# A change to a kernel

A Trainium2 kernel in raw Bass for eight cores. Each change is traced through the code before it is run; then its result is given, and at the end why.

## The inputs

From the reference program:

~~~python
D_MODEL = 1024
BATCH = 4
SEQ = 8192
DEPTH = 1
N_META = 16
ATT_HEAD_DIM = 128
ATT_HEADS = D_MODEL // ATT_HEAD_DIM
ATT_WIDTH = ATT_HEADS * ATT_HEAD_DIM
LRU_WIDTH = D_MODEL
LRU_BLOCK_DIM = 64
LRU_BLOCKS = LRU_WIDTH // LRU_BLOCK_DIM
MIX_WIDTH = ATT_WIDTH + LRU_WIDTH
IN_WIDTH = 4 * ATT_WIDTH + 2 * LRU_WIDTH
CONV_WIDTH = 4
LRU_C = 8.0
Q_BLOCK = 128
RMS_EPS = 1e-6
def setup_inputs(seed: int = 0) -> dict:
    key = jax.random.key(seed)
    ks = jax.random.split(key, 16)
    f32 = jnp.float32
    x = jax.random.normal(ks[0], (BATCH, SEQ, D_MODEL), f32)
    meta_tokens = jax.random.normal(ks[1], (N_META, D_MODEL), f32)
    pre_g = 1.0 + 0.02 * jax.random.normal(ks[2], (DEPTH, D_MODEL), f32)
    post_g = 1.0 + 0.02 * jax.random.normal(ks[3], (DEPTH, D_MODEL), f32)
    w_in = jax.random.normal(ks[4], (DEPTH, D_MODEL, IN_WIDTH), f32) * D_MODEL ** -0.5
    w_out = jax.random.normal(ks[5], (DEPTH, MIX_WIDTH, D_MODEL), f32) * MIX_WIDTH ** -0.5
    att_out_g = 1.0 + 0.02 * jax.random.normal(ks[6], (DEPTH, ATT_WIDTH), f32)
    lru_out_g = 1.0 + 0.02 * jax.random.normal(ks[7], (DEPTH, LRU_WIDTH), f32)
    conv_w = jax.random.normal(ks[8], (DEPTH, CONV_WIDTH, LRU_WIDTH), f32) * CONV_WIDTH ** -0.5
    conv_b = 0.1 * jax.random.normal(ks[9], (DEPTH, LRU_WIDTH), f32)
    gate_a_w = jax.random.normal(ks[10], (DEPTH, LRU_BLOCKS, LRU_BLOCK_DIM, LRU_BLOCK_DIM), f32) * LRU_BLOCK_DIM ** -0.5
    gate_a_b = 0.1 * jax.random.normal(ks[11], (DEPTH, LRU_WIDTH), f32)
    gate_x_w = jax.random.normal(ks[12], (DEPTH, LRU_BLOCKS, LRU_BLOCK_DIM, LRU_BLOCK_DIM), f32) * LRU_BLOCK_DIM ** -0.5
    gate_x_b = 0.1 * jax.random.normal(ks[13], (DEPTH, LRU_WIDTH), f32)
    a_c = jax.random.uniform(ks[14], (DEPTH, LRU_WIDTH), f32, 0.9, 0.999)
    a0 = a_c ** (1.0 / LRU_C)
    lru_lambda = jnp.log(a0) - jnp.log1p(-a0)
    return {"x": x, "meta_tokens": meta_tokens, "pre_g": pre_g, "post_g": post_g,
            "w_in": w_in, "w_out": w_out, "att_out_g": att_out_g, "lru_out_g": lru_out_g,
            "conv_w": conv_w, "conv_b": conv_b, "gate_a_w": gate_a_w, "gate_a_b": gate_a_b,
            "gate_x_w": gate_x_w, "gate_x_b": gate_x_b, "lru_lambda": lru_lambda}
~~~

## The kernel

This version passes the check below. Parts that the changes do not touch are left out, as marked.

~~~python
import numpy as np
import ml_dtypes
from contextlib import ExitStack
import concourse.bass as bass
import concourse.mybir as mybir
from concourse.bass_utils import run_bass_kernel_spmd
F32 = mybir.dt.float32
BF16 = mybir.dt.bfloat16
AF = mybir.ActivationFunctionType
ALU = mybir.AluOpType
D = 1024
NCH = 8
# ... lines 13 to 18 left out
def build(SEQ):
# ... lines 20 to 22 left out
    NBK = 2 * NQ + 1
    TOK = NBK * 128
    MYT = NQ * 128
    tiles = [(b0, min(4, NBK - b0)) for b0 in range(0, NBK, 4)]
    NT = len(tiles)
    nc = bass.Bass("TRN2", target_bir_lowering=False)
    pe, act, dve, pool, sp = nc.tensor, nc.scalar, nc.vector, nc.gpsimd, nc.sync
    def sem(name):
        return nc.alloc_semaphore(name=name)
    xs_d = nc.dram_tensor("xs", [TOK, D], F32, kind="ExternalInput").ap()
    win_d = nc.dram_tensor("w_in", [D, 6 * D], F32, kind="ExternalInput").ap()
    wout_d = nc.dram_tensor("w_out", [2 * D, D], F32, kind="ExternalInput").ap()
    vecs_d = nc.dram_tensor("vecs", [128, NV], F32, kind="ExternalInput").ap()
    pg_d = nc.dram_tensor("pg_bc", [128, D], F32, kind="ExternalInput").ap()
    gw_d = nc.dram_tensor("gatew", [128, 2, NCH, 128], F32, kind="ExternalInput").ap()
# ... lines 38 to 45 left out
    Ls = nc.dram_tensor("Ls", [NCH, 128, MYT], BF16).ap()
    win_v = win_d.rearrange("(c p) n -> p c n", p=128)
    wout_v = wout_d.rearrange("(c p) n -> p c n", p=128)
    Hq = nc.dram_tensor("Hq", [128, MYT], BF16).ap()
# ... lines 50 to 82 left out
    def my_blocks(b0, nb):
        return [bi for bi in range(nb) if (b0 + bi) % 2 == 0 and (b0 + bi) >= 2]
# ... lines 85 to 88 left out
    def const_sp():
        sp.dma_start(out=vecs[:], in_=vecs_d[:, :]).then_inc(s_ld0, 16)
        sp.dma_start(out=cbf[:], in_=cbf_d[:, :, :]).then_inc(s_ld0, 16)
        sp.dma_start(out=km[:], in_=km_d[:, :]).then_inc(s_ld0, 16)
        sp.dma_start(out=tm[:], in_=tm_d[:, :]).then_inc(s_ld0, 16)
# ... lines 94 to 111 left out
    const_sp()
    const_pool()
    const_act()
    const_dve()
    with ExitStack() as es:
        Wb = es.enter_context(nc.sbuf_tensor("Wb", [128, NCH, 6 * D], BF16))
        prg = es.enter_context(nc.sbuf_tensor("prg", [128, D], F32))
        GW = es.enter_context(nc.sbuf_tensor("GW", [128, 2, NCH, 128], BF16))
        Dg = es.enter_context(nc.sbuf_tensor("Dg", [128, NCH, 4, 128], BF16))
        xt = [es.enter_context(nc.sbuf_tensor(f"xt{i}", [128, D], F32)) for i in range(2)]
        ss = es.enter_context(nc.sbuf_tensor("ss", [128, 2, 3], F32))
        ub = [es.enter_context(nc.sbuf_tensor(f"ub{i}", [128, D], BF16)) for i in range(2)]
        uTs = [es.enter_context(nc.sbuf_tensor(f"uT{i}", [128, NCH, 4, 128], BF16)) for i in range(2)]
        kst = [es.enter_context(nc.sbuf_tensor(f"kst{i}", [128, 512], BF16)) for i in range(2)]
        vst = [es.enter_context(nc.sbuf_tensor(f"vst{i}", [128, 4, 128], BF16)) for i in range(2)]
        qst = [es.enter_context(nc.sbuf_tensor(f"qst{i}", [128, 256], BF16)) for i in range(2)]
        gst = [es.enter_context(nc.sbuf_tensor(f"gst{i}", [128, 256], BF16)) for i in range(2)]
        lst = [es.enter_context(nc.sbuf_tensor(f"lst{i}", [128, 256], BF16)) for i in range(2)]
        gar = es.enter_context(nc.sbuf_tensor("gar", [128, 256], F32))
        gt = es.enter_context(nc.sbuf_tensor("gt", [128, 256], F32))
        tgt = es.enter_context(nc.sbuf_tensor("tgt", [128, 256], F32))
        Gsg = es.enter_context(nc.sbuf_tensor("Gsg", [128, 5, 256], F32))
        xlb = es.enter_context(nc.sbuf_tensor("xlb", [128, NCH, 4 + 512], BF16))
        xc = es.enter_context(nc.sbuf_tensor("xc", [128, 512], F32))
        xcb = es.enter_context(nc.sbuf_tensor("xcb", [128, 512], BF16))
        trt = es.enter_context(nc.sbuf_tensor("trt", [128, 512], F32))
        tit = es.enter_context(nc.sbuf_tensor("tit", [128, 512], F32))
        tht = es.enter_context(nc.sbuf_tensor("tht", [128, 512], F32))
        At = es.enter_context(nc.sbuf_tensor("At", [128, 4, 512], F32))
        Vt = es.enter_context(nc.sbuf_tensor("Vt", [128, 4, 512], F32))
        T1 = es.enter_context(nc.sbuf_tensor("T1", [128, 4, 512], F32))
        Hc = [es.enter_context(nc.sbuf_tensor(f"Hc{i}", [128, 512], F32)) for i in range(2)]
        carry = es.enter_context(nc.sbuf_tensor("carry", [128, NCH], F32))
        hs2 = es.enter_context(nc.sbuf_tensor("hs2", [128, 256], F32))
        sqa = [es.enter_context(nc.sbuf_tensor(f"sqa{i}", [128, 256], F32)) for i in range(2)]
        sqs = es.enter_context(nc.sbuf_tensor("sqs", [128, 256], BF16))
        TP = es.enter_context(nc.psum_tensor("TP", [128, NCH, 128], BF16))
        PX = es.enter_context(nc.psum_tensor("PX", [128, 512], F32))
        PK = es.enter_context(nc.psum_tensor("PK", [128, 512], F32))
        PV = es.enter_context(nc.psum_tensor("PV", [128, 512], F32))
        PQ = es.enter_context(nc.psum_tensor("PQ", [128, 512], F32))
        PC = es.enter_context(nc.psum_tensor("PC", [128, 512], F32))
        PR = es.enter_context(nc.psum_tensor("PR", [128, 512], F32))
# ... lines 155 to 161 stand in the diff
        s_sq = sem("sqx")
        s_ms = sem("ms")
        s_rs = sem("rs")
        s_ub = sem("ub")
        s_tr = sem("tr")
        s_uT = sem("uT")
        s_px = sem("px")
        s_pq = sem("pq")
        s_pk = sem("pk")
        s_pga = sem("pga")
        s_pc = sem("pc")
        s_pv = sem("pvf")
        s_pgl = sem("pgl")
        s_pr = sem("pr")
        s_pi = sem("pi")
        s_xlb = sem("xlb")
        s_qev = sem("qev")
        s_kev = sem("kev")
        s_vev = sem("vev")
        s_ga = sem("ga")
        s_gmul = sem("gmul")
        s_tail = sem("tail")
        s_xc = sem("xc")
        s_xcb = sem("xcb")
        s_tgl = sem("tgl")
        s_gar = sem("gar")
        s_glr = sem("glr")
        s_gsg = sem("gsg")
        s_tr2 = sem("tanh_r")
        s_ti2 = sem("tanh_i")
        s_a = sem("a")
        s_th = sem("th")
        s_t1 = sem("t1")
        s_tm = sem("tmask")
        s_v2 = sem("v2")
        s_v3 = sem("v3")
        s_rt = sem("root")
        s_vb = sem("vb")
        s_scan = sem("scan")
        s_carry = sem("carry")
        s_h2 = sem("h2")
        s_hacc = sem("hacc")
        s_sqs = sem("sqs")
        s_lst = sem("lst")
        s_kst = [sem(f"kst{i}") for i in range(2)]
        s_vst = [sem(f"vst{i}") for i in range(2)]
        s_qst = [sem(f"qst{i}") for i in range(2)]
        s_gst = [sem(f"gst{i}") for i in range(2)]
        s_lout = [sem(f"lout{i}") for i in range(2)]
# ... lines 211 to 221 stand in the diff
        def v_unit(s):
            ti, cc, b0, nb, mb, QW, q0 = tile_of(s)
# ... lines 224 to 234 stand in the diff
            if len(mb) == 2:
                return t.rearrange("p (b t) -> p b t", b=4)[:, mb[0]:mb[0] + 3:2, :]
            return t[:, mb[0] * 128:(mb[0] + 1) * 128]
        def packed(t, mb):
            return t.rearrange("p (b t) -> p b t", b=2) if len(mb) == 2 else t
        def front_sp():
            def x_load(n):
                if n >= 2:
# ... lines 243 to 251 stand in the diff
                    for n in next_blocks(s, SQ_AT):
                        if n + 2 < NBK and n + 2 >= loaded:
                            x_load(n + 2)
                    sp.wait_ge(s_qev, s + 1)
                    sp.dma_start(out=Qs[cc, :, q0:q0 + QW], in_=qst[s % 2][:, :QW]).then_inc(s_qst[s % 2], 16)
                    sp.wait_ge(s_kev, s + 1)
                    sp.dma_start(out=KTs[cc, :, b0 * 128:b0 * 128 + nb * 128],
                                 in_=kst[s % 2][:, :nb * 128]).then_inc(s_kst[s % 2], 16)
                    sp.wait_ge(s_gmul, s + 1)
                    sp.dma_start(out=Gs[cc, :, q0:q0 + QW], in_=gst[s % 2][:, :QW]).then_inc(s_gst[s % 2], 16)
                    unit = v_unit(s)
                    if unit:
                        bi, half, v = unit
                        sp.wait_ge(s_vev, v + 1)
                        sp.dma_start(out=Vs.rearrange("h t d -> t h d")[(b0 + bi) * 128:(b0 + bi + 1) * 128,
                                                                        half * 4:(half + 1) * 4, :],
                                     in_=vst[v % 2][:, :, :]).then_inc(s_vst[v % 2], 16)
                p = s - 4
                if p >= 0:
                    ti, cc, b0, nb, mb, QW, q0 = tile_of(p)
                    sp.wait_ge(s_lst, p + 1)
                    sp.dma_start(out=Ls[cc, :, q0:q0 + QW], in_=lst[p % 2][:, :QW]).then_inc(s_lout[p % 2], 16)
                    if cc == NCH - 1:
# ... lines 275 to 283 stand in the diff
                t = ss[:, n % 2, :]
                pool.wait_ge(s_sq, n + 1)
                pool.tensor_scalar(out=t[:, 1:2], in0=t[:, 0:1], scalar1=1.0 / D, scalar2=EPS, op0=ALU.mult,
                                   op1=ALU.add).then_inc(s_ms, 1)
                pool.wait_ge(s_ms, n + 1)
                if n >= 2:
                    pool.wait_ge(s_ub, n - 1)
                pool.tensor_tensor(out=t[:, 2:3], in0=t[:, 1:2], in1=nhalf, op=ALU.pow).then_inc(s_rs, 1)
# ... lines 292 to 298 stand in the diff
                    ti, cc, b0, nb, mb, QW, q0 = tile_of(s)
                    TW = nb * 128
                    for n in next_blocks(s, SQ_AT):
                        norm(n)
                    pool.wait_ge(s_pc, s + 1)
                    pool.tensor_copy(out=xlb[:, cc, 1:4], in_=xlb[:, cc, TW + 1:TW + 4]).then_inc(s_tail, 1)
                p = s - 4
                if p >= 0:
                    ti, cc, b0, nb, mb, QW, q0 = tile_of(p)
                    TW = nb * 128
                    pool.wait_ge(s_scan, p + 1)
                    pool.tensor_copy(out=carry[:, cc:cc + 1], in_=Hc[p % 2][:, TW - 1:TW]).then_inc(s_carry, 1)
                    h = mine(Hc[p % 2][:, :], mb, nb)
                    if cc == 0:
                        if ti >= 2:
                            pool.wait_ge(s_sqs, ti - 1)
# ... lines 315 to 327 stand in the diff
        def front_pe():
            pe.wait_ge(s_ld0, 64)
            def transposes(n):
                pe.wait_ge(s_ub, n + 1)
                if n >= 1:
                    pe.wait_ge(s_uT, n)
# ... lines 334 to 347 stand in the diff
                        i = pe.matmul(out[:, :TW], lhsT=Wb[:, c, m + cc * 128:m + (cc + 1) * 128], rhs=rhs,
# ... lines 349 to 355 stand in the diff
                        i = pe.matmul(packed(PQ[:, :QW], mb), lhsT=Wb[:, c, m + cc * 128:m + (cc + 1) * 128], rhs=rhs,
                                      start=c == 0, stop=c == NCH - 1, skip_group_check=True)
                    return i
                if cc == 0:
                    pe.wait_ge(s_uT, b0 + nb)
                if s >= 1:
                    pe.wait_ge(s_xlb, s)
                wide(XC, PX).then_inc(s_px, 1)
                if s >= 1:
                    pe.wait_ge(s_tgl, s)
                    pe.wait_ge(s_glr, s)
                own(QC).then_inc(s_pq, 1)
                if s >= 1:
                    pe.wait_ge(s_kev, s)
                wide(KC, PK).then_inc(s_pk, 1)
                pe.wait_ge(s_qev, s + 1)
                own(AC).then_inc(s_pga, 1)
                pe.wait_ge(s_xlb, s + 1)
                if s == 0:
                    pe.wait_ge(s_zero, 9)
                    pe.wait_ge(s_dg, 32)
                    pe.wait_ge(s_gw, 16)
# ... lines 378 to 384 stand in the diff
                i.then_inc(s_pc, 1)
                unit = v_unit(s)
                if unit:
                    bi, half, v = unit
                    if ti == 0 and bi == 0:
                        pe.wait_ge(weight_group(VC, cc), 16)
                    if v >= 1:
                        pe.wait_ge(s_vev, v)
                    for c in range(NCH):
                        i = pe.matmul(PV[:, :], lhsT=uT[:, c, bi, :], rhs=Wb[:, c, VC + half * 512:VC + (half + 1) * 512],
                                      start=c == 0, stop=c == NCH - 1, skip_group_check=True)
                    i.then_inc(s_pv, 1)
                pe.wait_ge(s_ga, s + 1)
                pe.wait_ge(s_gar, s + 1)
                own(GC).then_inc(s_pgl, 1)
                for n in next_blocks(s, TR_AT):
                    transposes(n)
                pe.wait_ge(s_xcb, s + 1)
                if s >= 1:
                    pe.wait_ge(s_tr2, s)
                    pe.wait_ge(s_ti2, s)
                pe.matmul(PR[:, :TW], lhsT=GW[:, 0, cc, :], rhs=xcb[:, :TW], start=True, stop=True,
                          skip_group_check=True).then_inc(s_pr, 1)
                pe.matmul(PI[:, :TW], lhsT=GW[:, 1, cc, :], rhs=xcb[:, :TW], start=True, stop=True,
                          skip_group_check=True).then_inc(s_pi, 1)
        def front_act():
            def squares(n):
                act.wait_ge(s_x[n % 2], 16 * (n // 2 + 1))
                if n >= 2:
                    act.wait_ge(s_tr, n - 1)
                    act.wait_ge(s_rs, n - 1)
                act.activation(out=ub[n % 2][:], in_=xt[n % 2][:], func=AF.Square,
                               accum_out=ss[:, n % 2, 0:1]).then_inc(s_sq, 1)
            def evict(n):
# ... lines 419 to 431 stand in the diff
            act.wait_ge(s_der, 5)
            for s in range(NS + 1):
                if s == NS:
                    roots(NS // 4 - 1)
                    break
                ti, cc, b0, nb, mb, QW, q0 = tile_of(s)
# ... lines 438 to 444 stand in the diff
                    act.wait_ge(s_qst[s % 2], 16 * (s // 2))
                act.activation(out=qst[s % 2][:, :QW], in_=PQ[:, :QW], func=AF.Identity, scale=QSCALE).then_inc(s_qev, 1)
                act.wait_ge(s_pk, s + 1)
                if s >= 2:
                    act.wait_ge(s_kst[s % 2], 16 * (s // 2))
                act.activation(out=kst[s % 2][:, :TW], in_=PK[:, :TW], func=AF.Identity).then_inc(s_kev, 1)
                if s % 4 == 0 and s >= 4:
                    roots(s // 4 - 1)
                act.wait_ge(s_pga, s + 1)
                if s >= 1:
                    act.wait_ge(s_gmul, s)
                act.activation(out=gt[:, :QW], in_=PQ[:, :QW], func=AF.Tanh, scale=0.5).then_inc(s_ga, 1)
                act.activation(out=gar[:, :QW], in_=PQ[:, :QW], func=AF.Identity).then_inc(s_gar, 1)
                for n in next_blocks(s, SQ_AT):
                    squares(n)
                act.wait_ge(s_pgl, s + 1)
                if s >= 1:
                    act.wait_ge(s_gsg, s)
                act.activation(out=tgt[:, :QW], in_=PQ[:, :QW], func=AF.Tanh, scale=0.5).then_inc(s_tgl, 1)
                if s >= 5:
                    act.wait_ge(s_lst, s - 4)
                act.activation(out=Gsg[:, s % 5, :QW], in_=PQ[:, :QW], func=AF.Identity).then_inc(s_glr, 1)
                for n in next_blocks(s, TR_AT):
                    evict(n)
                act.wait_ge(s_pr, s + 1)
                if s >= 1:
                    act.wait_ge(s_th, s)
                act.activation(out=trt[:, :TW], in_=PR[:, :TW], func=AF.Tanh, scale=0.5, bias=hba(cc)).then_inc(s_tr2, 1)
                act.wait_ge(s_pi, s + 1)
                if s >= 1:
                    act.wait_ge(s_t1, s)
                act.activation(out=tit[:, :TW], in_=PI[:, :TW], func=AF.Tanh, scale=0.5, bias=hbx(cc)).then_inc(s_ti2, 1)
                act.wait_ge(s_tr2, s + 1)
                if s >= 4:
                    act.wait_ge(s_scan, s - 3)
                act.activation(out=At[:, s % 4, :TW], in_=trt[:, :TW], func=AF.Exp, scale=s1(cc),
                               bias=s1(cc)).then_inc(s_a, 1)
                if s >= 1:
                    act.wait_ge(s_v3, s)
                act.activation(out=tht[:, :TW], in_=trt[:, :TW], func=AF.Tanh, scale=s2(cc), bias=s2(cc)).then_inc(s_th, 1)
        def front_dve():
            def scaled(n):
                dve.wait_ge(s_rs, n + 1)
# ... lines 488 to 496 stand in the diff
                                              op0=ALU.mult).then_inc(s_dg, 1)
            for s in range(NS + 4):
                r = s - 1
                if 0 <= r < NS:
                    ti, cc, b0, nb, mb, QW, q0 = tile_of(r)
                    TW = nb * 128
                    dve.wait_ge(s_ti2, r + 1)
                    dve.wait_ge(s_xc, r + 1)
                    if r >= 4:
                        dve.wait_ge(s_vb, r - 3)
                    dve.scalar_tensor_tensor(out=T1[:, r % 4, :TW], in0=tit[:, :TW], scalar=1.0, in1=xc[:, :TW],
                                             op0=ALU.add, op1=ALU.mult).then_inc(s_t1, 1)
                    dve.wait_ge(s_a, r + 1)
                    if r >= 4:
                        dve.wait_ge(s_scan, r - 3)
                    dve.tensor_tensor(out=Vt[:, r % 4, :TW], in0=At[:, r % 4, :TW], in1=At[:, r % 4, :TW],
                                      op=ALU.mult).then_inc(s_v2, 1)
                    if ti == 0:
                        dve.wait_ge(s_t1, r + 1)
                        dve.tensor_tensor(out=T1[:, r % 4, 0:256], in0=T1[:, r % 4, 0:256], in1=tm[:, :],
                                          op=ALU.mult).then_inc(s_tm, 1)
                    dve.wait_ge(s_v2, r + 1)
                    dve.wait_ge(s_th, r + 1)
                    dve.scalar_tensor_tensor(out=Vt[:, r % 4, :TW], in0=Vt[:, r % 4, :TW], scalar=1.0, in1=tht[:, :TW],
                                             op0=ALU.add, op1=ALU.mult).then_inc(s_v3, 1)
                if s < NS:
                    ti, cc, b0, nb, mb, QW, q0 = tile_of(s)
                    TW = nb * 128
                    dve.wait_ge(s_gar, s + 1)
                    if s >= 2:
                        dve.wait_ge(s_gst[s % 2], 16 * (s // 2))
                    dve.scalar_tensor_tensor(out=gst[s % 2][:, :QW], in0=gt[:, :QW], scalar=1.0, in1=gar[:, :QW],
                                             op0=ALU.add, op1=ALU.mult).then_inc(s_gmul, 1)
                    dve.wait_ge(s_pc, s + 1)
                    if s >= 1:
                        dve.wait_ge(s_pi, s)
                    dve.tensor_scalar(out=xcb[:, :TW], in0=PC[:, :TW], scalar1=conv_b(cc), scalar2=None,
                                      op0=ALU.add).then_inc(s_xcb, 1)
                    if s >= 1:
                        dve.wait_ge(s_t1, s)
                    dve.tensor_scalar(out=xc[:, :TW], in0=PC[:, :TW], scalar1=conv_b(cc), scalar2=None,
                                      op0=ALU.add).then_inc(s_xc, 1)
                p = s - 4
                if p >= 0:
                    tip, cp, b0p, nbp, mbp, QWp, q0p = tile_of(p)
                    TWp = nbp * 128
# ... lines 543 to 549 stand in the diff
                    unit = v_unit(s)
                    if unit:
                        v = unit[2]
                        dve.wait_ge(s_pv, v + 1)
                        if v >= 2:
                            dve.wait_ge(s_vst[v % 2], 16 * (v // 2))
                        dve.tensor_copy(out=vst[v % 2][:, :, :],
                                        in_=PV[:, :].rearrange("p (h d) -> p h d", h=4)).then_inc(s_vev, 1)
# ... lines 558 to 564 stand in the diff
                        dve.wait_ge(s_h2, p - 1)
                        dve.wait_ge(s_lst, p - 1)
                    dve.tensor_tensor_scan(out=Hc[p % 2][:, :TWp], data0=At[:, p % 4, :TWp], data1=Vt[:, p % 4, :TWp],
                                           initial=carry[:, cp:cp + 1], op0=ALU.mult, op1=ALU.add).then_inc(s_scan, 1)
                if s < NS:
                    for n in next_blocks(s, SQ_AT):
                        scaled(n)
                if p >= 0:
                    dve.wait_ge(s_scan, p + 1)
                    dve.wait_ge(s_gsg, p + 1)
                    if p >= 2:
                        dve.wait_ge(s_lout[p % 2], 16 * (p // 2))
                    dve.scalar_tensor_tensor(out=packed(lst[p % 2][:, :QWp], mbp), in0=mine(Hc[p % 2][:, :], mbp, nbp),
                                             scalar=lgh(cp), in1=packed(Gsg[:, p % 5, :QWp], mbp), op0=ALU.mult,
                                             op1=ALU.mult).then_inc(s_lst, 1)
                if s < NS:
                    dve.wait_ge(s_glr, s + 1)
                    dve.scalar_tensor_tensor(out=Gsg[:, s % 5, :QW], in0=tgt[:, :QW], scalar=1.0,
                                             in1=Gsg[:, s % 5, :QW], op0=ALU.add, op1=ALU.mult).then_inc(s_gsg, 1)
        front_sp()
        front_pool()
        front_pe()
        front_act()
        front_dve()
        NV2 = 2 * NBK
        for eng in (sp, pe, act, dve, pool):
            for i in range(2):
                eng.wait_ge(s_kst[i], 16 * (NS // 2))
                eng.wait_ge(s_qst[i], 16 * (NS // 2))
                eng.wait_ge(s_gst[i], 16 * (NS // 2))
                eng.wait_ge(s_lout[i], 16 * (NS // 2))
                eng.wait_ge(s_vst[i], 16 * (NV2 // 2))
            eng.wait_ge(s_sqo, 16 * NT)
            eng.wait_ge(s_pi, NS)
            eng.wait_ge(s_th, NS)
    with ExitStack() as es:
        NCK = 3
        Kc = [[es.enter_context(nc.sbuf_tensor(f"Kc{a}{b}", [128, 1152], BF16)) for b in range(NCK)] for a in range(2)]
        Vc = [[es.enter_context(nc.sbuf_tensor(f"Vc{a}{b}", [128, 9, 128], BF16)) for b in range(NCK)] for a in range(2)]
        Qg = [[es.enter_context(nc.sbuf_tensor(f"Qg{a}{b}", [128, 512], BF16)) for b in range(2)] for a in range(2)]
        Gg = [[es.enter_context(nc.sbuf_tensor(f"Gg{a}{b}", [128, 512], BF16)) for b in range(2)] for a in range(2)]
        attg = [es.enter_context(nc.sbuf_tensor(f"attg{i}", [128, H, 512], BF16)) for i in range(2)]
        NE, NF, NXB, NL, NR, NW = 6, 2, 2, 3, 3, 3
# ... lines 608 to 616 left out
        hqb = es.enter_context(nc.sbuf_tensor("hqb", [128, MYT], BF16))
        Wo = es.enter_context(nc.sbuf_tensor("Wo", [128, 16, D], BF16))
        pg = es.enter_context(nc.sbuf_tensor("pg_s", [128, D], F32))
        lb = [es.enter_context(nc.sbuf_tensor(f"lb{i}", [128, NCH, 128], BF16)) for i in range(2)]
# ... lines 621 to 638 left out
        s_e = sem("e")
# ... lines 640 to 654 left out
        s_hq = sem("hq")
        s_pg = sem("pg")
# ... lines 657 to 676 left out
        for st in range(2):
            u = 0
            for G in range(NG):
                for h in range(st, H, 2):
                    for sb in range(4 * G + 3, -2, -1):
                        if sb % 4 == 3 and sb >= 0:
                            chunks[st].append((h, sb // 4))
                            chunk_end[st].append(None)
                        streams[st].append(dict(st=st, h=h, G=G, j0=4 * G, sb=sb, u=u, c=len(chunks[st]) - 1,
# ... lines 686 to 693 left out
        for i, it in enumerate(its):
            chunk_end[it["st"]][it["c"]] = i
            it["prod"] = i % 3 == 0 and it["sb"] > 0 and not it["diag"]
            if it["prod"]:
                prod_at.append(i)
            nprod.append(nprod[-1] + it["prod"])
            npair.append(npair[-1] + (not it["last"]))
            nrest.append(nrest[-1] + (not it["last"]))
            nend.append(nend[-1] + it["last"])
        ends = [i for i in range(n) if its[i]["last"]]
        end_of = {(its[i]["st"], its[i]["u"]): e for e, i in enumerate(ends)}
        unit_at = {(it["st"], it["u"]): it for it in its if it["first"]}
        group_at = [min(i for i in range(n) if its[i]["G"] == G) for G in range(NG)] + [n]
        LAG = 8
        NK = n + LAG + 72
        def job(k, back):
            for G in range(NG):
                t = k - back - group_at[G + 1] - LAG
                if 0 <= t < 64:
                    return G, t // 16, t // 8 % 2, t % 8
            return None
        def chunk_loads(st, c):
            return 16 * sum(2 if chunks[st][i][1] == 0 else 1 for i in range(c % NCK, c + 1, NCK))
        def att_sp():
            def chunk(st, c):
                h, m = chunks[st][c]
                b = c % NCK
                t0 = 128 + 1024 * m
                if c >= NCK:
                    sp.wait_ge(s_pv, chunk_end[st][c - NCK] + 1)
                sp.dma_start(out=Kc[st][b][:, 0:1024], in_=KTs[h, :, t0:t0 + 1024]).then_inc(s_kc[st][b], 16)
                sp.dma_start(out=Vc[st][b][:, 0:8, :].rearrange("p (s two) d -> p s (two d)", two=2),
                             in_=Vs[h, t0:t0 + 1024, :].rearrange("(s i two) d -> i s (two d)", i=128,
                                                                  two=2)).then_inc(s_vc[st][b], 16)
                if m == 0:
                    sp.dma_start(out=Kc[st][b][:, 1024:1152], in_=KTs[h, :, 0:128]).then_inc(s_kc[st][b], 16)
                    sp.dma_start(out=Vc[st][b][:, 8, :], in_=Vs[h, 0:128, :]).then_inc(s_vc[st][b], 16)
            def queries(st, u):
                it = unit_at[(st, u)]
                q0 = it["j0"] * 128
                if u >= 2:
                    sp.wait_ge(s_attg, end_of[(st, u - 2)] + 1)
                sp.dma_start(out=Qg[st][u % 2][:], in_=Qs[it["h"], :, q0:q0 + 512]).then_inc(s_qg[st][u % 2], 16)
                sp.dma_start(out=Gg[st][u % 2][:], in_=Gs[it["h"], :, q0:q0 + 512]).then_inc(s_gg[st][u % 2], 16)
            for st in range(2):
                queries(st, 0)
                chunk(st, 0)
# ... lines 741 to 749 stand in the diff
                    if it["cfirst"] and it["c"] + 2 < len(chunks[st]):
                        chunk(st, it["c"] + 2)
                    if it["sb"] == 4 * it["G"] and it["u"] >= 1 and it["u"] + 1 < NU:
                        queries(st, it["u"] + 1)
                now = job(k, -8)
                if now and now[2] == 0 and now[3] == 0:
                    j = 4 * now[0] + now[1]
                    if j >= 2:
                        sp.wait_ge(s_yl, 2 * (j - 1))
                        sp.wait_ge(s_ot, j - 1)
                    sp.dma_start(out=lb[j % 2][:, :, :],
                                 in_=Ls.rearrange("c p t -> p c t")[:, :, j * 128:(j + 1) * 128]).then_inc(s_lb[j % 2], 16)
                    sp.dma_start(out=xr[j % 2][:], in_=xs_d[(2 * j + 2) * 128:(2 * j + 3) * 128, :]).then_inc(s_xr[j % 2], 16)
                now = job(k, 8)
                if now and now[2] == 1 and now[3] == 7:
                    j = 4 * now[0] + now[1]
                    sp.wait_ge(s_ot, j + 1)
                    sp.dma_start(out=y_d[j * 128:(j + 1) * 128, :], in_=ot[j % 2][:]).then_inc(s_out[j % 2], 16)
# ... lines 768 to 773 stand in the diff
            pool.wait_ge(s_nh, 1)
            def square_sum(i):
                it = its[i]
                if not it["last"]:
                    return
                e, a = nend[i], it["G"] % 2
                pool.wait_ge(s_sqo2, e + 1)
                if it["h"] == 0:
                    if it["G"] >= 2:
                        pool.wait_ge(s_accb, it["G"] - 1)
                    pool.tensor_copy(out=acc[a][:, :], in_=sqf[e % 2][:, :]).then_inc(s_acc, 1)
                else:
                    pool.wait_ge(s_acc, e)
                    pool.tensor_tensor(out=acc[a][:, :], in0=acc[a][:, :], in1=sqf[e % 2][:, :],
                                       op=ALU.add).then_inc(s_acc, 1)
                if it["h"] == H - 1:
                    pool.wait_ge(s_acc, e + 1)
                    if it["G"] >= 1:
                        pool.wait_ge(s_ssa, it["G"])
                    pool.tensor_copy(out=accb[:, :], in_=acc[a][:, :]).then_inc(s_accb, 1)
            for k in range(NK):
                if 0 <= k - 3 < n:
                    square_sum(k - 3)
                now = job(k, 1)
                if now and now[1:] == (0, 0, 0):
                    G = now[0]
                    if G == 0:
                        pool.wait_ge(s_msl2, 1)
                        pool.tensor_tensor(out=rl[:, :], in0=msl[:, :], in1=nh[:, :], op=ALU.pow).then_inc(s_rl, 1)
                    pool.wait_ge(s_msa, G + 1)
                    pool.tensor_tensor(out=ra[:, 4 * G:4 * G + 4], in0=msa[:, 4 * G:4 * G + 4], in1=nh[:, 0:4],
                                       op=ALU.pow).then_inc(s_ra, 1)
                now = job(k, 2)
                if now and now[2] == 1 and now[3] == 7:
                    j = 4 * now[0] + now[1]
                    s = j % 2
                    pool.wait_ge(s_sy, j + 1)
                    if j >= 2:
                        pool.wait_ge(s_on, j - 1)
                    pool.tensor_scalar(out=ssy[:, s * 4 + 1:s * 4 + 2], in0=ssy[:, s * 4:s * 4 + 1], scalar1=1.0 / D,
                                       scalar2=EPS, op0=ALU.mult, op1=ALU.add).then_inc(s_my, 1)
                    pool.wait_ge(s_my, j + 1)
                    pool.tensor_tensor(out=ssy[:, s * 4 + 2:s * 4 + 3], in0=ssy[:, s * 4 + 1:s * 4 + 2], in1=nhalf,
# ... lines 817 to 823 left out
        def att_pe():
            def scores(i):
# ... lines 826 to 831 left out
                if i >= 1:
                    pe.wait_ge(s_e, i)
# ... lines 834 to 885 left out
            def group_sums(k):
# ... lines 887 to 890 left out
                if G == 0:
                    pe.wait_ge(s_hq, 16)
                    for j in range(NQ):
                        m = pe.matmul(YA[:, j:j + 1], lhsT=hqb[:, j * 128:(j + 1) * 128], rhs=onesb[:, 0:1],
# ... lines 895 to 904 left out
            def project(k):
# ... lines 906 to 931 left out
                for c in (2 * o - 6, 2 * o - 5) if 3 <= o < 7 else ():
                    m = pe.matmul(YL[:, :], lhsT=lb[j % 2][:, c, :], rhs=Wo[:, 8 + c, hh * 512:(hh + 1) * 512],
                                  start=c == 0, stop=c == NCH - 1, skip_group_check=True)
                    if c == NCH - 1:
# ... lines 936 to 947 left out
        def att_act():
            def expz(i):
# ... lines 950 to 954 left out
                if it["last"]:
                    act.activation(out=E[i % NE][:, 0, :], in_=Z[:, 0, :], func=AF.Exp).then_inc(s_e, 1)
                else:
                    act.activation(out=E[i % NE][:, :, c0:512], in_=Z[:, :, c0:512], func=AF.Exp).then_inc(s_e, 1)
            def logs(i):
# ... lines 960 to 967 left out
                act.wait_ge(s_e, i + 1)
# ... lines 969 to 971 left out
                elif it["sb"] == 0:
# ... lines 973 to 1015 left out
        def att_dve():
            def one_plus(i):
# ... lines 1018 to 1020 left out
                dve.wait_ge(s_e, i + 1)
# ... lines 1022 to 1049 left out
            def weights(i):
# ... lines 1051 to 1058 left out
                elif it["prod"]:
# ... lines 1060 to 1092 left out
            def project(k):
# ... lines 1094 to 1119 left out
                if now and now[2] == 1 and now[3] == 7:
# ... lines 1121 to 1123 left out
                    if j == 0:
                        dve.wait_ge(s_pg, 16)
                    if j >= 2:
                        dve.wait_ge(s_out[s], 16 * (j // 2))
                    dve.scalar_tensor_tensor(out=ot[s][:], in0=yt[s][:], scalar=ssy[:, s * 4 + 2:s * 4 + 3], in1=pg[:, :],
# ... lines 1129 to 1150 left out
def host_inputs(x, meta_tokens, pre_g, post_g, w_in, w_out, att_out_g, lru_out_g, conv_w, conv_b,
# ... lines 1152 to 1154 left out
    NBK = 2 * NQ + 1
# ... lines 1156 to 1173 left out
    for a, gw in enumerate((gate_a_w[0], gate_x_w[0])):
        gw = np.asarray(gw, f32)
        for nblk in range(16):
            cc, o = divmod(nblk, 2)
# ... lines 1178 to 1187 left out
    for core in range(2 * B):
        b, par = divmod(core, 2)
# ... lines 1190 to 1201 left out
        in_maps.append(dict(xs=xs, w_in=w_in0, w_out=w_out0, vecs=vecs, pg_bc=pg_bc, prg_bc=prg_bc, gatew=gatew, cbf=cbf,
# ... lines 1203 to 1205 left out
def kernel(**inputs):
# ... lines 1207 to 1215 left out
    for core in range(2 * B):
        b, par = divmod(core, 2)
# ... lines 1218 to 1221 left out
~~~

## The check

Each version is built for the chip and then run in the instruction-level simulator with its race detector on. The run must end, and the outputs must be finite and agree with the reference within bounds. A version can fail by a data race, a semaphore race, a deadlock, NaN or inf, wrong values, a read of memory that it has not written, or a refusal by the build. The simulator fills memory that was never written with NaN and refuses most reads of bytes that still belong to an earlier tile. The race detector takes semaphore waits and drains, with what follows from them, as order. Queue order serves between TensorE's matmuls and transposes, except in the row-tile case below; on another engine it does not order a compute instruction's write after an earlier compute instruction's read, whatever the distance. It also counts as data races, when nothing orders them, two engines on one PSUM bank and 32-partition quadrant, reads included; two matmuls from different row tiles of one tiling mode into one bank and quadrant; and two Pool instructions in which different Q7 cores both read or both write the same 16 partitions, the cores being counted from each operand's start partition. A wait on an engine's compute instruction covers its earlier compute instructions. Most reads of SBUF or PSUM bytes last written under another tensor's name are refused, padding included.

## Change 1, to the kernel above

~~~diff
--- before.py
+++ after.py
@@ -155,7 +155,7 @@
         PI = es.enter_context(nc.psum_tensor("PI", [128, 512], F32))
         s_prg = sem("prg")
         s_gw = sem("gw")
-        s_wg = [sem(f"wg{i}") for i in range(12)]
+        s_wg = [sem(f"wg{i}") for i in range(27)]
         s_dg = sem("dg")
         s_zero = sem("zero")
         s_x = [sem(f"x{i}") for i in range(2)]
@@ -211,11 +211,25 @@
         s_sqo = sem("sqo")
         NS = NT * NCH
         QC, KC, VC, AC, XC, GC = (i * D for i in range(6))
-        WORD = [(m, half) for half in range(2) for m in (XC, QC, KC, AC, VC, GC)]
+        WORD = []
+        for cc in range(4):
+            for m in (XC, QC, KC, AC, VC, GC):
+                if m != VC:
+                    WORD.append((m + cc * 128, 128))
+                elif cc == 0:
+                    WORD.append((m, 512))
+        WORD += [(m + 512, 512) for m in (XC, QC, KC, AC, VC, GC)]
+        ORDER = [(ti, cc) for half in range(2) for ti in range(2) for cc in range(4 * half, 4 * half + 4)]
+        ORDER += [(ti, cc) for ti in range(2, NT) for cc in range(NCH)]
+        STEP = {x: s for s, x in enumerate(ORDER)}
+        def before(s):
+            ti, cc = ORDER[s]
+            return STEP[ti - 1, cc]
         def weight_group(m, cc):
-            return s_wg[WORD.index((m, cc // 4))]
+            at = m + cc * 128 if cc < 4 and m != VC else m + cc // 4 * 512
+            return s_wg[[x for x, w in WORD].index(at)]
         def tile_of(s):
-            ti, cc = divmod(s, NCH)
+            ti, cc = ORDER[s]
             b0, nb = tiles[ti]
             mb = my_blocks(b0, nb)
             return ti, cc, b0, nb, mb, len(mb) * 128, (b0 + mb[0] - 2) // 2 * 128
@@ -224,11 +238,14 @@
             bi, half = cc % 4, cc // 4
             if bi >= nb:
                 return None
-            return bi, half, 2 * b0 + half * nb + bi
+            return bi, half, sum(ORDER[r][1] % 4 < tiles[ORDER[r][0]][1] for r in range(s))
         def next_blocks(s, at):
-            ti, cc = divmod(s, NCH)
-            if ti + 1 >= NT:
+            ti, cc = ORDER[s]
+            if ti == 0 or ti + 1 >= NT:
                 return []
+            if ti == 1:
+                cc = 2 * (cc - 4) + (at is TR_AT) if cc >= 4 else -1
+                return [8 + bi for bi in range(4) if ((0, 2, 2, 4), (1, 3, 5, 5))[at is TR_AT][bi] == cc]
             return [4 * (ti + 1) + bi for bi in range(tiles[ti + 1][1]) if at[bi] == cc]
         SQ_AT, TR_AT = (0, 1, 3, 5), (1, 2, 4, 6)
         def mine(t, mb, nb):
@@ -243,9 +260,9 @@
                     sp.wait_ge(s_ub, n - 1)
                 sp.dma_start(out=xt[n % 2][:], in_=xs_d[n * 128:(n + 1) * 128, :]).then_inc(s_x[n % 2], 16)
             sp.dma_start(out=prg[:], in_=prg_d[:, :]).then_inc(s_prg, 16)
-            for n in range(tiles[0][1] + 2):
+            for n in range(10):
                 x_load(n)
-            loaded = tiles[0][1] + 2
+            loaded = 10
             for s in range(NS + 4):
                 if s < NS:
                     ti, cc, b0, nb, mb, QW, q0 = tile_of(s)
@@ -275,9 +292,10 @@
                         sp.wait_ge(s_sqs, ti + 1)
                         sp.dma_start(out=Hq[:, q0:q0 + QW], in_=sqs[:, :QW]).then_inc(s_sqo, 16)
         def front_pool():
-            for i, (m, half) in enumerate(WORD):
-                pool.dma_start(out=Wb[:, :, m + half * 512:m + (half + 1) * 512],
-                               in_=win_v[:, :, m + half * 512:m + (half + 1) * 512]).then_inc(s_wg[i], 16)
+            for i, (m, w) in enumerate(WORD):
+                if i == 6:
+                    pool.wait_ge(s_x[1], 32)
+                pool.dma_start(out=Wb[:, :, m:m + w], in_=win_v[:, :, m:m + w]).then_inc(s_wg[i], 16)
                 if i == 0:
                     pool.dma_start(out=GW[:, :, :, :], in_=gw_d[:, :, :, :]).then_inc(s_gw, 16)
             def norm(n):
@@ -292,7 +310,7 @@
             for c in range(NCH):
                 pool.memset(xlb[:, c, 0:4], 0.0).then_inc(s_zero, 1)
             pool.memset(carry[:, :], 0.0).then_inc(s_zero, 1)
-            for n in range(tiles[0][1]):
+            for n in range(8):
                 norm(n)
             for s in range(NS + 4):
                 if s < NS:
@@ -315,13 +333,13 @@
                         pool.tensor_tensor(out=packed(sqa[ti % 2][:, :QW], mb), in0=h, in1=h,
                                            op=ALU.mult).then_inc(s_h2, 1)
                     else:
-                        pool.wait_ge(s_hacc, (NCH - 1) * ti + cc - 1)
+                        pool.wait_ge(s_hacc, sum(ORDER[r][1] > 0 for r in range(p)))
                         pool.tensor_tensor(out=packed(hs2[:, :QW], mb), in0=h, in1=h, op=ALU.mult).then_inc(s_h2, 1)
                         pool.wait_ge(s_h2, p + 1)
                         pool.tensor_tensor(out=sqa[ti % 2][:, :QW], in0=sqa[ti % 2][:, :QW], in1=hs2[:, :QW],
                                            op=ALU.add).then_inc(s_hacc, 1)
                     if cc == NCH - 1:
-                        pool.wait_ge(s_hacc, (NCH - 1) * (ti + 1))
+                        pool.wait_ge(s_hacc, sum(ORDER[r][1] > 0 for r in range(p + 1)))
                         if ti >= 1:
                             pool.wait_ge(s_sqo, 16 * ti)
                         pool.tensor_copy(out=sqs[:, :QW], in_=sqa[ti % 2][:, :QW]).then_inc(s_sqs, 1)
@@ -334,14 +352,14 @@
                 for c in range(NCH):
                     m = pe.transpose(out=TP[:, c, :], in_=ub[n % 2][:, c * 128:(c + 1) * 128], identity=identb)
                 m.then_inc(s_tr, 1)
-            for n in range(tiles[0][1]):
+            for n in range(8):
                 transposes(n)
             for s in range(NS):
                 ti, cc, b0, nb, mb, QW, q0 = tile_of(s)
                 TW = nb * 128
                 uT = uTs[ti % 2]
                 def wide(m, out):
-                    if ti == 0 and cc % 4 == 0:
+                    if ti == 0 and cc <= 4:
                         pe.wait_ge(weight_group(m, cc), 16)
                     for c in range(NCH):
                         rhs = uT[:, c, :nb, :].rearrange("p b t -> p (b t)") if nb == 4 else uT[:, c, 0, :]
@@ -349,7 +367,7 @@
                                       start=c == 0, stop=c == NCH - 1, skip_group_check=True)
                     return i
                 def own(m):
-                    if ti == 0 and cc % 4 == 0:
+                    if ti == 0 and cc <= 4:
                         pe.wait_ge(weight_group(m, cc), 16)
                     for c in range(NCH):
                         rhs = uT[:, c, mb[0]:mb[0] + 3:2, :] if len(mb) == 2 else uT[:, c, mb[0], :]
@@ -378,7 +396,7 @@
                 if s >= 1:
                     pe.wait_ge(s_xc, s)
                 if ti >= 1:
-                    pe.wait_ge(s_tail, s - NCH + 1)
+                    pe.wait_ge(s_tail, before(s) + 1)
                 for j in range(4):
                     i = pe.matmul(PC[:, :TW], lhsT=Dg[:, cc, j, :], rhs=xlb[:, cc, 1 + j:1 + j + TW], start=j == 0,
                                   stop=j == 3, skip_group_check=True)
@@ -419,13 +437,13 @@
                 ti, bi = n // 4, n % 4
                 act.wait_ge(s_tr, n + 1)
                 if ti >= 2 and bi == 0:
-                    act.wait_ge(s_pgl, NCH * (ti - 1))
+                    act.wait_ge(s_pgl, STEP[ti - 2, NCH - 1] + 1)
                 act.activation(out=uTs[ti % 2][:, :, bi, :], in_=TP[:, :, :], func=AF.Identity).then_inc(s_uT, 1)
             def roots(b):
                 TW = tile_of(4 * b)[3] * 128
                 act.wait_ge(s_v3, 4 * (b + 1))
                 act.activation(out=Vt[:, :, :TW], in_=Vt[:, :, :TW], func=AF.Sqrt, scale=0.25).then_inc(s_rt, 1)
-            for n in range(tiles[0][1]):
+            for n in range(8):
                 squares(n)
                 evict(n)
             act.wait_ge(s_zero, 9)
@@ -438,7 +456,7 @@
                 TW = nb * 128
                 act.wait_ge(s_px, s + 1)
                 if ti >= 1:
-                    act.wait_ge(s_tail, s - NCH + 1)
+                    act.wait_ge(s_tail, before(s) + 1)
                 act.activation(out=xlb[:, cc, 4:4 + TW], in_=PX[:, :TW], func=AF.Identity).then_inc(s_xlb, 1)
                 act.wait_ge(s_pq, s + 1)
                 if s >= 2:
@@ -488,9 +506,9 @@
                 dve.scalar_tensor_tensor(out=ub[n % 2][:], in0=xt[n % 2][:], scalar=ss[:, n % 2, 2:3], in1=prg[:, :],
                                          op0=ALU.mult, op1=ALU.mult).then_inc(s_ub, 1)
             dve.wait_ge(s_prg, 16)
-            for n in range(tiles[0][1]):
+            for n in range(8):
                 scaled(n)
-                if n == 0:
+                if n == 7:
                     for c in range(NCH):
                         for j in range(4):
                             dve.tensor_scalar(out=Dg[:, c, j, :], in0=identb, scalar1=conv_w(c, j), scalar2=None,
@@ -543,7 +561,7 @@
                     dve.wait_ge(s_rt, p // 4 + 1)
                     dve.wait_ge(s_t1, p + 1)
                     if tip == 0:
-                        dve.wait_ge(s_tm, p + 1)
+                        dve.wait_ge(s_tm, cp + 1)
                     dve.tensor_tensor(out=Vt[:, p % 4, :TWp], in0=T1[:, p % 4, :TWp], in1=Vt[:, p % 4, :TWp],
                                       op=ALU.mult).then_inc(s_vb, 1)
                 if s < NS:
@@ -558,7 +576,7 @@
                 if p >= 0:
                     dve.wait_ge(s_vb, p + 1)
                     if tip >= 1:
-                        dve.wait_ge(s_carry, p - NCH + 1)
+                        dve.wait_ge(s_carry, before(p) + 1)
                     else:
                         dve.wait_ge(s_zero, 9)
                     if p >= 2:
@@ -741,9 +759,10 @@
             for st in range(2):
                 queries(st, 1)
                 chunk(st, 1)
-            sp.dma_start(out=hqb[:], in_=Hq[:, :]).then_inc(s_hq, 16)
-            sp.dma_start(out=pg[:], in_=pg_d[:, :]).then_inc(s_pg, 16)
             for k in range(NK):
+                if k == 8:
+                    sp.dma_start(out=hqb[:], in_=Hq[:, :]).then_inc(s_hq, 16)
+                    sp.dma_start(out=pg[:], in_=pg_d[:, :]).then_inc(s_pg, 16)
                 if k < n:
                     it = its[k]
                     st = it["st"]
@@ -768,6 +787,7 @@
             for s in range(2):
                 sp.wait_ge(s_out[s], 16 * (NQ // 2))
         def att_pool():
+            pool.wait_ge(s_e, 8)
             for g in range(4):
                 pool.dma_start(out=Wo[:, 4 * g:4 * g + 4, :], in_=wout_v[:, 4 * g:4 * g + 4, :]).then_inc(s_wo, 16)
             pool.memset(nh[:, :], -0.5).then_inc(s_nh, 1)
~~~

### Trace

1. The hunks, in order.
   - `s_wg` grows from 12 to 27 semaphores.
   - `WORD` is rebuilt as (start, width) pairs. `ORDER`, `STEP` and `before` are new; `weight_group` uses the new `WORD` and `tile_of` uses `ORDER`.
   - `v_unit` counts units along `ORDER`. `next_blocks` has new cases for `ti` 0 and 1.
   - `front_sp` loads ten x blocks up front (`xt`, `s_x`, `s_ub`).
   - `front_pool` issues 27 weight DMAs into `Wb`, with `pool.wait_ge(s_x[1], 32)` before the one at `i == 6`.
   - Norms, transposes, squares, evicts and scaled run for 8 blocks up front.
   - `s_hacc`, `s_tail`, `s_pgl`, `s_tm` and `s_carry` thresholds follow `ORDER`. The `Dg` build moves to `n == 7`.
   - In attention, the `hqb` and `pg` loads move to `k == 8`, and `att_pool` first waits `s_e >= 8`.

2. Weight groups. `cc` 0 gives six entries, `cc` 1 to 3 give five each, and the second half gives six: 6 + 15 + 6 = 27, equal to the `s_wg` length. `weight_group(KC, 2)` looks for KC + 256, which is in the list. `weight_group(VC, 0)` finds VC, and `weight_group(m, 5)` finds m + 512. Starts do not repeat. PE waits while `ti == 0 and cc <= 4`; the `cc` 4 group covers columns 512 to 1023, so `cc` 5 to 7 need none. V waits at `bi == 0`, which is `cc` 0 and 4. This closes.

3. Step order. With SEQ = 8192 and 128-row blocks, 65 blocks give NT = 17 and NS = 136. Steps 0–3 are tile 0 `cc` 0–3, steps 4–7 tile 1 `cc` 0–3, steps 8–11 tile 0 `cc` 4–7, steps 12–15 tile 1 `cc` 4–7, and step 16 is tile 2 `cc` 0. `before(4)` is 0, so the tail wait is 1; `before(12)` is 8, so 9; `before(16)` is 0, so 1. Each names the step that last used the channel, and the pool increments `s_tail` once per step. `s_tm` rises once per tile-0 step, in `cc` order, so `cp + 1` fits.

4. Does overwriting `uTs[0]` race with steps 8–11? `evict(8)` waits `s_pgl >= STEP[0, 7] + 1` = 12. Step 11 is the last reader of tile 0, and `own(GC).then_inc(s_pgl, 1)` follows its other uses of `uT`. Closed by that wait.

5. Block schedule for tile 2. SQ gives n = 8 at step 12, n = 9 and 10 at step 13, and n = 11 at step 14. TR gives 8 at step 12, 9 at step 13, and 10 and 11 at step 14. `squares(10)` waits `s_tr >= 9`, met at step 12. `squares(11)` waits `s_tr >= 10`, met at step 13. `norm(10)` waits `s_ub >= 9`, met by `scaled(8)`. No cycle appears here.

6. The pool's new wait. The lines are:
   `if i == 6:` / `pool.wait_ge(s_x[1], 32)`.
   The question is who raises `s_x[1]` to 32. Only `x_load` does, with `.then_inc(s_x[n % 2], 16)`. Odd blocks count: n = 1 brings it to 16 and n = 3 brings it to 32. The Trainium skill's DMA page has a DMA add 16 when complete, so block 1 alone cannot supply 32.

7. What must happen before SP issues `x_load(3)`? `if n >= 2:` leads to `sp.wait_ge(s_ub, n - 1)`:
   - n = 0, 1: no wait.
   - n = 2: waits `s_ub >= 1`.
   - n = 3: waits `s_ub >= 2`.
   SP runs these in order, so at the start `s_x[0]` = 16, `s_x[1]` = 16 and SP stands at `s_ub >= 1`.

8. Who raises `s_ub`? Only `scaled(n)` on DVE, ending in `.then_inc(s_ub, 1)`. Its first line is `dve.wait_ge(s_rs, n + 1)`, so `scaled(0)` needs `s_rs >= 1`.

9. Who raises `s_rs`? Only `norm(n)`, by `pool.tensor_tensor(... op=ALU.pow).then_inc(s_rs, 1)`. The calls `for n in range(8): norm(n)` stand after the whole `for i, (m, w) in enumerate(WORD)` loop on the same pool stream. `def norm` only defines the function and emits nothing where it stands.

10. By hand, the pool stream is:
    - `const_pool()`, then the DMAs for i = 0 (with the `GW` load after it) to i = 5;
    - the wait for `s_x[1] >= 32`;
    - the DMAs i = 6 to 26;
    - the `xlb` and `carry` memsets;
    - `norm(0)`, `norm(1)` and so on.
    The pool halts at `s_x[1]` = 16. ACT runs `squares(0)`, raising `s_sq` to 1, then waits in `evict(0)` for `s_tr >= 1`. PE waits in `transposes(0)` for `s_ub >= 1`. DVE waits in `scaled(0)` for `s_rs >= 1`. SP waits for `s_ub >= 1`.

11. Can anything leave the ring? Pool needs SP's `x_load(3)`; SP needs DVE's `scaled(0)`, then `scaled(1)`; DVE needs the pool's `norm(0)`, then `norm(1)`; and the pool is before both. The skill's big-picture page gives each engine its own instruction stream, and nothing in the pool's own stream jumps past its wait. A path would need another source for `s_x[1]`, `s_ub` or `s_rs`. The semaphores are created inside this front section, and the bodies of `x_load`, `scaled` and `norm` that use them are printed with single increments. The cycle does not depend on timing: the pool's DMAs already issued only fill `Wb` and `GW`.

12. Remaining places. Per-tile `s_hacc` counts skip the `cc` 0 entries: at p = 4 (tile 1 `cc` 0) none is waited on, and at p = 5 the sum over earlier entries is 3 (steps 1–3), which matches one increment per non-zero `cc`. `sqa[ti % 2]` keeps both tiles apart while they interleave. The reuse of `sqa[0]` by tile 2 (p = 16) waits `s_sqs >= 1`, raised at p = 11. This closes.

13. `Dg` at `n == 7`: PE first needs `s_dg >= 32` at step 0, after the eight transposes, and DVE reaches the build after `scaled(7)`. No cycle comes from it. In attention, `pool.wait_ge(s_e, 8)` delays `Wo` and the `nh` memset until eight exps. The early score and exp lines are partly left out, so whether an exp needs the pool cannot be read; the run does not get that far.

14. Forecast. The ring of steps 6–11 is met first, within the first microseconds and on every schedule: pool at `s_x[1] >= 32`, SP at `s_ub >= 1`, DVE at `s_rs >= 1`. PE and ACT stop behind it. No other checked place shows a fault ahead of it, so the version should stop with all five engines waiting.

Verdict before the run: it deadlocks (chance of passing: 2 in 100).

### Result

The version deadlocked.

~~~text
DeadlockException: Deadlock detected!
simulate(): machine quiescent with 5 timeline(s) still parked — deadlock:
  Core 0: PL waits for SP, SP waits for DVE, DVE waits for PL.
  Core 0: PL is stuck at I-1580 (EventSemaphore, just before kernel.py:298): x1 (Sem136) is 16 and must be >= 32. SP I-68 (DMACopy, kernel.py:261) would add 16, but comes 3 instructions after I-65, where SP is stuck; 30 more instructions would add to it.
  Core 0: SP is stuck at I-65 (EventSemaphore, just before kernel.py:261): ub (Sem140) is 0 and must be >= 1. DVE I-17302 (TensorScalarPtr, kernel.py:506) would add 1, but comes 1 instruction after I-17301, where DVE is stuck; 64 more instructions would add to it.
  Core 0: DVE is stuck at I-17301 (EventSemaphore, just before kernel.py:506): rs (Sem139) is 0 and must be >= 1. PL I-1614 (TensorTensor, kernel.py:309) would add 1, but comes 34 instructions after I-1580, where PL is stuck; 64 more instructions would add to it.
  Core 0: ACT is stuck at I-12913 (EventSemaphore, just before kernel.py:441): tr (Sem141) is 0 and must be >= 1. PE I-3045 (Matmult, kernel.py:353) would add 1, but comes 8 instructions after I-3037, where PE is stuck; 64 more instructions would add to it.
  Core 0: PE is stuck at I-3037 (EventSemaphore, just before kernel.py:353): ub (Sem140) is 0 and must be >= 1. DVE I-17302 (TensorScalarPtr, kernel.py:506) would add 1, but comes 1 instruction after I-17301, where DVE is stuck; 64 more instructions would add to it.
~~~

## Trying a fix

Steps 6 to 11 found it: PL holds x1 (Sem136) at 16, needs 32; SP needs ub 1, DVE needs rs 1, and norm(0) stands behind PL's wait. The added wait must count only block 1's load, 16, which needs no norm; later weight DMAs stay held behind early x loads.

~~~diff
--- before.py
+++ after.py
@@ -295,5 +295,5 @@
             for i, (m, w) in enumerate(WORD):
                 if i == 6:
-                    pool.wait_ge(s_x[1], 32)
+                    pool.wait_ge(s_x[1], 16)
                 pool.dma_start(out=Wb[:, :, m:m + w], in_=win_v[:, :, m:m + w]).then_inc(s_wg[i], 16)
                 if i == 0:
~~~

x_load(1) has no wait, so s_x[1] reaches 16 and the pool goes on to norm(0). The increment from x_load(3) follows scaled(1) and norm(1), hence the pool's wait, so no semaphore race arises. The interleaved tiles and the tile 2 block schedule recount cleanly. The main risk is a fault in attention, where exps 0 to 7 must likely need nothing from the delayed pool. Chance of passing: 85 in 100.

The patched version passed the check.

The run confirms that the ring is gone and, since the check ran to its end, that `pool.wait_ge(s_e, 8)` does not deadlock in it; the patched version was not run on a chip. The patch cures the fault but holds weights 6 to 26 behind block 1 alone, not blocks 2 and 3. So "must count only block 1's load" is too strong: by the printed code, 32 could stay with `norm(0)` and `norm(1)` ahead of the wait (not run).

## Why change 1 failed

The deciding rule is that an engine's wait may not depend, through other engines, on an instruction that stands later in that engine's own stream. It comes from the code and the message. Before the change, the weight loop in `front_pool` had no wait in it, so the Pool stream always went on to its norms.

A chip would likely hang too (not run): the Trainium skill's page on debugging hangs lists an unsatisfiable set of semaphore waits as a cause.

The trace in hindsight. The forecast was right. Steps 6 to 11 decided it, and step 10 also places PE and ACT correctly.

Step 3 is false at "`before(16)` is 0, so 1". `ORDER[16]` is (2, 0), so `before(16)` is `STEP[1, 0]` = 4 and the tail wait is 5. This did not touch the finding.

Step 13 left open whether an early exp needs the Pool. The patched version keeps `pool.wait_ge(s_e, 8)` and passes, so that wait does not deadlock in the simulator. Step 14's "within the first microseconds" is a guess.

To carry over. When a wait is added to an engine's stream, follow the increments that it needs back through the waits that stand before them on each engine, and check that no link needs an instruction placed after the new wait in the same stream.
